# A change to a kernel

A Trainium2 kernel in raw Bass. Each change is traced through the code before it is run; then its result is given, and at the end why.

## The inputs

From the reference program:

~~~python
D_MODEL = 1024
BATCH = 1
SEQ = 256
DEPTH = 1
DEC_BATCH = 1
DEC_SEQ = 64
PAST_LEN = 128
CHUNK = 64
A_HEADS = 8
A_DK = 128
A_DV = 128
D_A = A_HEADS * A_DK
D_B = D_MODEL // 2
CONV_K = 31
N_EXPERTS = 16
N_GROUPS = 4
EXP_PER_GROUP = N_EXPERTS // N_GROUPS
TOP_K = 2
D_FF = D_MODEL
MASK_SCORE = -1.0e4
N_IN = 4 * D_A + 2 * D_B + 2 * D_MODEL
SPLITS = [D_A, 2 * D_A, 3 * D_A, 4 * D_A, 4 * D_A + D_B, 4 * D_A + 2 * D_B,
          4 * D_A + 2 * D_B + D_MODEL]
DN_ALPHA = (2 * DEPTH) ** 0.25
DN_BETA = (8 * DEPTH) ** -0.25
LN_EPS = 1e-5
kernel_name = "hgrn2_conformer_gated_moe_stream_step"
_drawn_inputs = setup_inputs
def setup_inputs(seed: int = 0) -> dict:
    key = jax.random.key(seed)
    ks = jax.random.split(key, 32)
    n = lambda i, s: jax.random.normal(ks[i], s, jnp.float32)
    return {
        "x_prompt": n(0, (BATCH, SEQ, D_MODEL)),
        "x_sample": n(1, (DEC_BATCH, DEC_SEQ, D_MODEL)),
        "state_hgrn": 0.3 * n(2, (DEPTH, DEC_BATCH, A_HEADS, A_DK, A_DV)),
        "state_conv": 0.5 * n(3, (DEPTH, DEC_BATCH, CONV_K - 1, D_B)),
        "ln_in_g": 1.0 + 0.05 * n(4, (D_MODEL,)),
        "ln_in_b": 0.05 * n(5, (D_MODEL,)),
        "w_in": n(6, (DEPTH, D_MODEL, N_IN)) * D_MODEL ** -0.5,
        "lb_logits": 0.5 * n(7, (DEPTH, D_A)),
        "hg_norm_g": 1.0 + 0.05 * n(8, (DEPTH, A_DV)),
        "w_o_a": n(9, (DEPTH, D_A, D_MODEL)) * (D_A ** -0.5 * DN_BETA),
        "conv_w": n(10, (DEPTH, CONV_K, D_B)) * CONV_K ** -0.5,
        "conv_b": 0.02 * n(11, (DEPTH, D_B)),
        "cn_g": 1.0 + 0.05 * n(12, (DEPTH, D_B)),
        "cn_b": 0.05 * n(13, (DEPTH, D_B)),
        "w_o_b": n(14, (DEPTH, D_B, D_MODEL)) * (D_B ** -0.5 * DN_BETA),
        "w_out": n(15, (DEPTH, D_MODEL, D_MODEL)) * (D_MODEL ** -0.5 * DN_BETA),
        "ln1_g": 1.0 + 0.05 * n(16, (DEPTH, D_MODEL)),
        "ln1_b": 0.05 * n(17, (DEPTH, D_MODEL)),
        "w_router": n(18, (D_MODEL, N_EXPERTS)) * D_MODEL ** -0.5,
        "router_bias": 0.01 * n(19, (N_EXPERTS,)),
        "w_gate_e": n(20, (DEPTH, N_EXPERTS, D_MODEL, D_FF)) * D_MODEL ** -0.5,
        "w_up_e": n(21, (DEPTH, N_EXPERTS, D_MODEL, D_FF)) * D_MODEL ** -0.5,
        "w_down_e": n(22, (DEPTH, N_EXPERTS, D_FF, D_MODEL)) * (D_FF ** -0.5 * DN_BETA),
        "ln2_g": 1.0 + 0.05 * n(23, (DEPTH, D_MODEL)),
        "ln2_b": 0.05 * n(24, (DEPTH, D_MODEL)),
    }
def setup_inputs(seed=0):
    import zlib
    import numpy as np
    out = dict(_drawn_inputs(seed))
    spreads = {}
    factors = {'state_hgrn': 6.875, 'hg_norm_g': 4.051, 'conv_b': 4.279, 'cn_g': 4.054, 'cn_b': 3.331}
    for name, (base, spread) in spreads.items():
        noise = np.random.default_rng([zlib.crc32(name.encode()), seed]).standard_normal(out[name].shape)
        drawn = base * np.exp(spread * noise) if base else spread * noise
        out[name] = __import__('jax').numpy.asarray(drawn.astype(out[name].dtype))
    for name, factor in factors.items():
        out[name] = (out[name] * factor).astype(out[name].dtype)
    return out
~~~

## The kernel

This version passes the check below. Parts that the changes do not touch are left out, as marked.

~~~python
from contextlib import ExitStack
import concourse.bass as bass
from concourse import mybir
F32 = mybir.dt.float32
F32R = mybir.dt.float32r
BF16 = mybir.dt.bfloat16
I32 = mybir.dt.int32
ALU = mybir.AluOpType
ACT = mybir.ActivationFunctionType
AX_X = mybir.AxisListType.X
P = 128
D = 1024
KT = D // P
SEQ, DEC = 256, 64
T = SEQ + DEC
HEADS = 8
DB = 512
CT = DB // P
# ... lines 19 to 21 left out
CW = UW - HALO
NE = 16
GR = 4
CAP = 64
# ... lines 26 to 29 left out
PARTS = 12
# ... lines 31 to 34 left out
TILES = [(0, 128), (128, 128), (256, 64)]
LV = [64, 32, 16, 8, 4, 2, 1]
BLK = 64
LW = 7 * BLK
# ... lines 39 to 42 left out
COFF = {"ident": 0, "reset": 128, "tri": 128 + T, "i64": 256 + T, "i16": 320 + T, "i4": 336 + T}
CWID = 340 + T
PV, PH, PG, PB, PARAMS = 0, CT * 64, CT * 64 + 9, CT * 64 + 17, CT * 64 + 25
Q0, F0, V0, G0, UA0, UB0, GA0, GB0 = 0, D, 2 * D, 3 * D, 4 * D, 4 * D + DB, 5 * D, 6 * D
def shape_constants():
    import numpy as np
    c = np.zeros((P, CWID), np.float32)
    c[:, 0:P] = np.eye(P)
    c[:, COFF["reset"]:COFF["reset"] + T] = 1.0
# ... lines 52 to 58 stand in the diff
    m = [(s // (2 * h) == t // (2 * h)) & (s % (2 * h) < h) & (t % (2 * h) >= h) for h in LV[1:]]
    m.append(s == t)
# ... lines 61 to 67 stand in the diff
OB_BANKS = [3, 4, 0, 1]
class Chain:
    def __init__(self, eng, sem, per=0):
        self.eng, self.sem, self.per, self.base, self.n = eng, sem, per, 0, 0
    def turn(self, i):
        self.base, self.n = (i * self.per if self.per else 0), 0
    def __call__(self, ins):
        self.n += 1
        ins.then_inc(self.sem, 1)
        self.eng.wait_ge(self.sem, self.base + self.n)
    def end(self):
        assert self.n == self.per, (self.n, self.per)
def signal(eng, ins, sem, value):
    ins.then_inc(sem, 1)
    eng.wait_ge(sem, value)
def build(nc, a, o):
    with ExitStack() as ctx:
        def sb(name, shape, dt=F32):
            return ctx.enter_context(nc.sbuf_tensor(name, shape, dt))
        def sem(name):
            return ctx.enter_context(nc.semaphore(name))
        with ExitStack() as early:
            x_at, w_at = 8 * D, 16 * D
            split_t, split_x, _, split_w = (early.enter_context(nc.sbuf_tensor(name, [P, n], F32R)) for name, n in (
# ... lines 92 to 114 left out
        rstd3 = sb("rstd3", [P, 3])
# ... lines 116 to 120 left out
        ps = ctx.enter_context(nc.psum_tensor("ps", [P, 8, 512], F32))
# ... lines 122 to 131 left out
        i64 = cst[:, COFF["i64"]:COFF["i64"] + CAP]
        i16 = cst[:, COFF["i16"]:COFF["i16"] + NE]
        i4 = cst[:, COFF["i4"]:COFF["i4"] + GR]
        x0f, _, maskf = carve(0, 3 * D, 2 * D + DB + P, LW)
# ... lines 136 to 139 left out
        (hq, hk, hV, he, hw, hls, hb, heb, hqeb, hkde, hkT, hAM, hAS, hSA, hosq, hrs, hebl, _, hSst, hSo) = carve(
            0, 2 * T, 2 * T, 384, T, T, T, T, T, T, T, 384, 3 * LW, 384, P, T, T, 4, 892, 2 * P, 2 * P)
        two = lambda v: v.rearrange("p (b n) -> p b n", b=2)
        hq, hk, hSst, hSo, hebl = two(hq), two(hk), two(hSst), two(hSo), two(hebl)
        hV, hkT, hAS, hAM = (v.rearrange("p (b n) -> p b n", b=3) for v in (hV, hkT, hAS, hAM))
        X = [ring[:, 0, b].rearrange("p k n -> p (k n)")[:, 0:XW] for b in range(2)]
        mTf, sgbf, _, t12f, cnf, csq = carve(0, KT * T, KT * T, 2 * T, 2 * T, CT * T, CT * CW)
# ... lines 147 to 155 left out
        gb1 = gb1f.rearrange("p (g n) -> p g n", g=2)
        x1 = mid[:, 0:3 * D].rearrange("p (t n) -> p t n", t=3)
# ... lines 158 to 164 stand in the diff
        ePm, eGm, eGT = (v.rearrange("p (t n) -> p t n", t=3) for v in (ePm, eGm, eGT))
        wrt = wrt.rearrange("p (k n) -> p k n", k=KT)
        L16, S16, Z16, M16, N16, O1, O2, GT16 = (v.rearrange("p (t n) -> p t n", t=3) for v in (L16, S16, Z16, M16, N16, O1, O2, GT16))
        PS6 = PS6.rearrange("p (m s) -> p m s", s=6)
# ... lines 169 to 175 stand in the diff
        x_in = [sem(f"x_in{t}") for t in range(3)]
        setup_done, dve_step, act_step = sem("setup_done"), sem("dve_step"), sem("act_step")
# ... lines 178 to 186 left out
        wh_in = [sem(f"wh_in{b}") for b in range(2)]
# ... lines 188 to 194 stand in the diff
            sem(n) for n in ("cmean_done", "cdiff_ready", "csq_ready", "cvar_done", "crs_ready", "cz_ready", "cn_ready"))
# ... lines 196 to 199 left out
        mix_done, var1, rstd1, x1_ready, x1T_done, x1T_sb = (sem(n) for n in ("mix_done", "var1", "rstd1", "x1_ready", "x1T_done", "x1T_sb"))
        yacc_ready = sem("yacc_ready")
        logit_done, lmax_ready, lexp_ready, chosen, pos_done, routed = (
# ... lines 203 to 209 stand in the diff
        w_ob_k = a["w_o_b"][0].rearrange("(k p) n -> p k n", p=P)
        def column(tiles, c):
            return tiles[bass.ds(c, 1)].rearrange("o p n -> (o p) n")
# ... lines 213 to 219 left out
        SLOT, PC = 8 * D, D
        xhF, xh = parts(split_x, 0, KT * T)
        _, xl = parts(split_x, KT * T, KT * T)
        whF, wh = parts(split_w, 0, 3 * PC)
        _, wl = parts(split_w, 3 * PC, 3 * PC)
# ... lines 225 to 247 left out
        def _(sp):
# ... lines 249 to 261 left out
            def load_state(i, b):
                sp.dma_start(hSst[:, b, :], a["state_hgrn"][0, 0, bass.ds(2 * i + b, 1)].rearrange("o p n -> (o p) n")).then_inc(st_in[b], 16)
# ... lines 264 to 280 left out
            with sp.Fori(1, 4) as i:
                for b in range(2):
                    sp.wait_ge(h["v_done"], 2 * i + b - 1)
                    load_head(i, b)
                    sp.wait_ge(h["so_ready"], 2 * i + b - 1)
# ... lines 286 to 312 left out
            sp.dma_start(gb1[:, 0, :], bcast(a["ln1_g"][0], D)).then_inc(gb1_in, 16)
            sp.dma_start(gb1[:, 1, :], bcast(a["ln1_b"][0], D)).then_inc(gb1_in, 16)
            sp.wait_ge(cn_ready, 8)
            sp.dma_start(g2, bcast(a["ln2_g"][0], D)).then_inc(gb2_in, 16)
            experts = [a[n] for n in ("w_gate_e", "w_up_e", "w_down_e")]
            def load_group(i, g):
                src = experts[g % PARTS // 4]
                sp.dma_start(wslot[:, g % SLOTS, :], column(src, 4 * (2 * i + g // PARTS) + g % 4)).then_inc(group_in[g % SLOTS], 16)
# ... lines 321 to 330 left out
            sp.dma_start(rb, bcast(a["router_bias"], NE)).then_inc(router_in, 16)
# ... lines 332 to 334 left out
            sp.dma_start(b2, bcast(a["ln2_b"][0], D)).then_inc(gb2_in, 16)
# ... lines 336 to 338 left out
            with sp.Fori(1, PAIRS // 2) as i:
                for g in range(2 * PARTS):
                    sp.wait_ge(e["group_used"], 2 * PARTS * i + g - SLOTS + 1)
                    load_group(i, g)
            sp.wait_ge(routed, 1)
            more = sp.value_load(flag[0:1, :], min_val=0, max_val=1)
            with sp.If(more != 0):
                with sp.Fori(1, ROUNDS) as r:
                    with sp.Fori(0, PAIRS // 2) as i:
# ... lines 348 to 353 stand in the diff
                sp.wait_ge(y_ready, t + 1)
                dst = o["y_prompt"][0, t0:t0 + c] if t < 2 else o["y_sample"][0]
                sp.dma_start(dst, yacc[0:c, t, :]).then_inc(y_stored, 16)
            sp.wait_ge(y_stored, 48)
        @block.tensor
        def _(pe):
            def mm(out, lhsT, rhs, start, stop):
                return pe.matmul(out, lhsT, rhs, start=start, stop=stop)
            def to_features(src, ready, done, copied, banks, first=0, end=3):
                for t in range(first, end):
                    n = TILES[t][1]
                    pe.wait_ge(ready, t + 1)
                    for hf in range(2):
                        bank = banks[2 * t + hf]
                        if bank in banks[:2 * t + hf]:
                            pe.wait_ge(copied, banks.index(bank) + 1)
                        for k in range(4):
                            last = pe.transpose(ps[:, bank, k * P:k * P + n], src[0:n, t, (4 * hf + k) * P:(4 * hf + k + 1) * P], ident[0:n, 0:n])
                        last.then_inc(done, 1)
            pe.wait_ge(ident_in, 16)
            for t, (ready, value) in enumerate(((x0_mid, 2), (x0_ready, 1), (x0_ready, 2))):
                t0, n = TILES[t]
                pe.wait_ge(ready, value)
# ... lines 377 to 403 left out
            def cur_q(i, b, first, after_rms):
# ... lines 405 to 407 left out
                if after_rms:
                    pe.wait_ge(h["rstd_ready"], 2 * i + b - 1)
# ... lines 410 to 415 left out
            def cur_v(i, b, first):
                pe.wait_ge(wh_in[b], i * 48 + (16, 48)[b])
                if not first:
                    pe.wait_ge(h["v_sb"], 2 * i + b)
# ... lines 420 to 422 left out
            def levels(i, b, first):
                n1 = 2 * i + b
                pe.wait_ge(h["xr_ready"], n1 + 1)
                pe.wait_ge(h["xk_ready"], n1 + 1)
                if not first:
                    pe.wait_ge(h["am_ready"], 2 * n1)
                    pe.wait_ge(h["ac_ready"], n1)
# ... lines 430 to 443 left out
            def prev_kT(i, b, first):
                pe.wait_ge(h["kdec_ready"], 2 * i + b + 1)
                if not first:
                    pe.wait_ge(h["so_ready"], 2 * i + b)
# ... lines 448 to 450 left out
            def prev_states(i, b):
                n1 = 2 * i + b
                pe.wait_ge(h["kT_sb"], n1 + 1)
                pe.wait_ge(h["v_sb"], n1 + 1)
# ... lines 455 to 457 left out
            def prev_out(i, b, first):
                n1 = 2 * i + b
                if not first:
                    pe.wait_ge(h["o_out"], n1 + 1)
# ... lines 462 to 474 stand in the diff
                pe.wait_ge(h["q_sb"], n1 + 2)
                pe.wait_ge(h["osq_ready"], n1 + 1)
                mm(ps[:, 1, 0:T], ones, hosq, True, True).then_inc(h["rms_done"], 1)
            def head_turn(cur, prev, pprev, first=False, first_prev=False):
# ... lines 479 to 512 left out
            pe.wait_ge(h["rstd_ready"], 7)
            conv_gate(0)
            pe.wait_ge(h["am_ready"], 16)
            conv_value(1)
            prev_out(3, 1, False)
            pe.wait_ge(h["v_sb"], 8)
            conv_gate(1)
            pe.wait_ge(h["osq_ready"], 8)
            pe.wait_ge(h["ac_ready"], 8)
            mm(ps[:, 4, 0:T], ones, hosq, True, True).then_inc(h["rms_done"], 1)
            conv_value(2)
            pe.wait_ge(h["so_ready"], 8)
# ... lines 525 to 529 left out
            pe.wait_ge(h["o_out"], 9)
# ... lines 531 to 586 left out
            for t, (t0, n) in enumerate(TILES):
                for k in range(KT):
                    for hf in range(2):
                        last = mm(ps[0:n, 2 * t + hf, :], mT[:, k, t0:t0 + n], so[:, k, hf * 512:hf * 512 + 512], k == 0, k == KT - 1)
                    if k == 0:
# ... lines 592 to 597 stand in the diff
            def logits(t):
                t0, n = TILES[t]
                pe.wait_ge(x1T_sb, 2 * t + 2)
                for k in range(KT):
# ... lines 602 to 614 stand in the diff
            mm(ps[:, 0, 2 * NE:3 * NE], ones, rt[:, 1, 1, :], False, True).then_inc(pos_done, 1)
# ... lines 616 to 622 stand in the diff
                    for hf in range(2):
# ... lines 624 to 627 left out
            def group(g, i):
                pe.wait_ge(group_in[g % SLOTS], 16 * (2 * PARTS // SLOTS) * i + 16 * (g // SLOTS) + 16)
            def gather(n, b, y_used):
                pe.wait_ge(e["pick_ready"], n + 1)
                if y_used is not None:
                    pe.wait_ge(e["y_added"], y_used)
# ... lines 634 to 644 stand in the diff
                for g in range(PARTS * b + 4, PARTS * b + 8):
                    group(g, i)
                    both(2, eXT[b], g).then_inc(e["group_used"], 1)
            def hidden_T(n):
# ... lines 649 to 652 left out
                pe.wait_ge(e["gpick_ready"], n + 1)
# ... lines 654 to 662 left out
            def scatter(n):
                pe.wait_ge(e["eos_ready"], n + 1)
                pe.wait_ge(e["eGT_sb"], n + 1)
                for t, (_, c) in enumerate(TILES):
                    for hf in range(2):
                        j = 2 * t + hf
                        if j >= 2:
                            pe.wait_ge(e["y_added"], 6 * n + j - 1)
                        mm(ps[0:c, 4 + j % 2, :], eGT[:, t, 0:c], eos[:, hf * 512:hf * 512 + 512], True, True).then_inc(e["y_done"], 1)
# ... lines 672 to 676 left out
            def last_scatter(n):
                pe.wait_ge(e["eos_ready"], n + 1)
                for t, (_, c) in enumerate(TILES):
                    for hf in range(2):
                        mm(ps[0:c, 2 * t + hf, :], eGT[:, t, 0:c], eos[:, hf * 512:hf * 512 + 512], False, True).then_inc(e["y_done"], 1)
            def expert_pair(i, b, begin=False, end=False):
# ... lines 683 to 690 left out
                if end:
# ... lines 692 to 694 left out
                    pe.wait_ge(e["y_added"], 6 * n)
# ... lines 696 to 701 stand in the diff
                expert_pair(i, 0)
                expert_pair(i, 1)
            expert_pair(PAIRS // 2 - 1, 0)
            expert_pair(PAIRS // 2 - 1, 1, end=True)
# ... lines 706 to 715 left out
            with pe.If(more != 0):
# ... lines 717 to 720 left out
                pe.wait_ge(e["y_added"], 6 * PAIRS * ROUNDS)
                pe.wait_ge(e["eos_ready"], PAIRS * ROUNDS)
                for t, (_, c) in enumerate(TILES):
                    for hf in range(2):
                        last = mm(ps[0:c, 2 * t + hf, :], ident[0:c, 0:c], yacc[0:c, t, hf * 512:hf * 512 + 512], True, True)
                last.then_inc(e["y_back"], 1)
        @block.scalar
        def _(act):
            step = Chain(act, act_step)
# ... lines 730 to 739 stand in the diff
                        act.wait_ge(done, 2 * t + hf + 1)
                        src = ps[:, banks[2 * t + hf], :].rearrange("p (k n) -> p k n", k=4)[:, :, 0:n]
                        signal(act, act.activation(dst[:, 4 * hf:4 * hf + 4, t0:t0 + n], src, ACT.Copy), copied, 2 * t + hf + 1)
            cc = Chain(act, h["hc_act"], 6)
            pc = Chain(act, h["hp_act"], 1)
# ... lines 745 to 840 left out
            def prev_cross(i, b, first):
                n = 2 * i + b
                act.wait_ge(h["am_ready"], 2 * n + 1)
# ... lines 844 to 846 left out
            def prev_sa(i, b, first):
                n = 2 * i + b
                act.wait_ge(h["s_done"], n + 1)
                if not first:
                    act.wait_ge(h["so_ready"], n)
                    act.wait_ge(h["o_done"], n)
                signal(act, act.activation(hSA, ps[:, 7, 0:P], ACT.Copy), h["sa_sb"], n + 1)
            def prev_square(i, b, first):
                n = 2 * i + b
                act.wait_ge(h["o_done"], n + 1)
                if not first:
                    act.wait_ge(h["rms_done"], n)
                signal(act, act.activation(hosq, ps[:, 6, 0:T], ACT.Square), h["osq_ready"], n + 1)
            def store_states(i, b):
                n = 2 * i + b
                act.wait_ge(h["so_ready"], n + 1)
                for s, name in enumerate(("new_hgrn_prompt", "new_hgrn_sample")):
                    act.dma_start(o[name][0, 0, bass.ds(n, 1)].rearrange("o p n -> (o p) n"), hSo[:, s, :]).then_inc(h["so_stored"], 16)
            def pprev_rms(i, b, bank=1):
                n = 2 * i + b
                act.wait_ge(h["rms_done"], n + 1)
                act.wait_ge(h["o_out"], n + 1)
# ... lines 869 to 958 left out
            act.wait_ge(h["so_stored"], 256)
# ... lines 960 to 973 left out
            for t in range(3):
                rstd_of(var1, rstd1, step, t)
            copy_features(x1T, x1T_done, x1T_sb, X1_BANKS)
            act.wait_ge(lmax_ready, 1)
            signal(act, act.activation(L16, L16, ACT.Exp), lexp_ready, 1)
            act.wait_ge(x1_ready, 3)
# ... lines 980 to 986 stand in the diff
                signal(act, act.activation(ehs, ps[:, 0:2, :].rearrange("p b n -> p (b n)"), ACT.Silu), e["silu_ready"], n + 1)
# ... lines 988 to 992 left out
            def down_copy(n):
                act.wait_ge(e["group_used"], PARTS * n + 12)
# ... lines 995 to 1009 left out
            with act.Fori(0, PAIRS // 2 - 1) as i:
                expert_pair(i, 0)
# ... lines 1012 to 1034 stand in the diff
                pool.wait_ge(h["b_ready"], n + 1)
                for lv, hs in enumerate(LV):
# ... lines 1037 to 1039 left out
                    ins = pool.tensor_tensor(xv, bv[:, :, hs - 1:hs].to_broadcast([P, w // (2 * hs), hs]), bv[:, :, 0:hs], ALU.subtract)
# ... lines 1041 to 1043 left out
            def key_side(i, b):
# ... lines 1045 to 1047 left out
                for lv, hs in enumerate(LV):
# ... lines 1049 to 1051 left out
                    ins = pool.tensor_tensor(xv, xv, kv, ALU.mult)
                    if lv < 6:
                        cc(ins)
                signal(pool, ins, h["xk_ready"], n + 1)
                cc.end()
# ... lines 1057 to 1084 stand in the diff
            head_turn((0, 1), (0, 0), True)
            with pool.Fori(1, 4) as i:
# ... lines 1087 to 1090 left out
        def _(dve):
            step = Chain(dve, dve_step)
# ... lines 1093 to 1095 left out
            step(dve.memset(ones, 1.0))
            signal(dve, dve.memset(uc[:, :, 0:HALO], 0.0), setup_done, 1)
# ... lines 1098 to 1107 stand in the diff
            def mean0(t, n):
                signal(dve, dve.bn_aggr(mv[0:n, t, :], stats[0:n, t, :, :].rearrange("p s n -> p (s n)")), var0, t + 1)
            def normal0(t, n):
                dve.wait_ge(rstd0, t + 1)
                signal(dve, dve.tensor_scalar(x0[0:n, t, :], x0[0:n, t, :], mv[0:n, t, 0:1], rstd3[0:n, t:t + 1], ALU.subtract, ALU.mult), x0_ready, t)
# ... lines 1113 to 1148 left out
            dve.wait_ge(mask_in, 16)
# ... lines 1150 to 1155 stand in the diff
            def forget_in(i, b, first):
                n = 2 * i + b
                cc.turn(n)
# ... lines 1159 to 1168 left out
            def level_decay(i, b):
                n = 2 * i + b
                for lv, hs in enumerate(LV):
# ... lines 1172 to 1174 left out
                    ins = dve.tensor_tensor(xv[:, :, hs:2 * hs], bv[:, :, hs:2 * hs], bv[:, :, hs - 1:hs].to_broadcast([P, w // (2 * hs), hs]), ALU.subtract)
# ... lines 1176 to 1178 left out
            def query_side(i, b):
# ... lines 1180 to 1182 left out
                for lv, hs in enumerate(LV):
# ... lines 1184 to 1186 left out
                    ins = dve.tensor_tensor(xv, xv, qv, ALU.mult)
# ... lines 1188 to 1200 left out
            def level_mask(i, b, first):
                n = 2 * i + b
                dve.wait_ge(h["a_done"], 2 * n + 1)
                if not first:
                    dve.wait_ge(h["as_ready"], 2 * n - 1)
                wide = mask.rearrange("p (o n) -> p o n", o=1).to_broadcast([P, 2, LW])
                signal(dve, dve.tensor_tensor(hAM[:, 0:2, :], ps[:, 4:6, 0:LW], wide, ALU.mult), h["am_ready"], 2 * n + 1)
            def last_mask(i, b, first):
                n = 2 * i + b
                dve.wait_ge(h["a_done"], 2 * n + 2)
# ... lines 1211 to 1216 stand in the diff
                dve.wait_ge(h["sa_sb"], n + 1)
                if not first:
                    dve.wait_ge(h["so_stored"], 32 * n)
                pc(dve.scalar_tensor_tensor(hSo[:, 0, :], hSA, hebl[:, b, 0:1], ps[:, 7, P:2 * P], ALU.mult, ALU.add))
                dve.wait_ge(st_in[b], i * 16 + 16)
                signal(dve, dve.scalar_tensor_tensor(hSo[:, 1, :], hSst[:, b, :], hebl[:, b, 1:2], ps[:, 7, 2 * P:3 * P], ALU.mult, ALU.add), h["so_ready"], n + 1)
                pc.end()
            def pprev_out(i, b):
                n = 2 * i + b
                dve.wait_ge(h["rstd_exp"], n + 1)
                signal(dve, dve.scalar_tensor_tensor(oT[:, bass.ds(n, 1), :].rearrange("p o n -> p (o n)"), ps[:, 6, 0:T], hv[:, 8:9], hrs, ALU.mult, ALU.mult), h["o_out"], n + 2)
            def head_turn(cur, nxt, prev, pprev, first=False, first_prev=False):
                forget_in(*cur, first or first_prev)
                level_decay(*cur)
# ... lines 1231 to 1236 stand in the diff
                    w_low(*nxt, 0)
                if prev:
                    prev_final(*prev, first_prev)
                if first:
                    w_low(*nxt, 1)
                query_side(*cur)
# ... lines 1243 to 1252 left out
            head_turn((3, 0), (3, 1), (2, 1), (2, 0))
# ... lines 1254 to 1259 stand in the diff
            def conv_gate(c):
                b = c % 2
                vc(dve.tensor_copy(uc[:, c, HALO + SEQ:2 * HALO + SEQ], vt[:, c, 34:64]))
                dve.wait_ge(sgu_ready, c + 1)
                vc(dve.tensor_tensor(uc[:, c, HALO:HALO + SEQ], ps[:, U_BANKS[c][0], 0:SEQ], sgu[:, b, 0:SEQ], ALU.mult))
                signal(dve, dve.tensor_tensor(uc[:, c, 2 * HALO + SEQ:UW], ps[:, U_BANKS[c][0], SEQ:T], sgu[:, b, SEQ:T], ALU.mult), u_ready, c + 1)
# ... lines 1266 to 1326 left out
            for c in range(CT):
                ins = dve.tensor_tensor(cT[:, c, :], cT[:, c, :], crs, ALU.subtract)
# ... lines 1329 to 1334 left out
            for c in range(CT):
                ins = dve.tensor_tensor(cT[:, c, :], cT[:, c, :], crs, ALU.mult)
# ... lines 1337 to 1342 left out
            for d in range(KT):
                dve.wait_ge(yb_done, d + 1)
                step(dve.tensor_tensor(t12[:, d % 2, :], ps[:, OB_BANKS[d % 4], 0:T], sgb[:, d, :], ALU.mult))
                signal(dve, dve.tensor_tensor(mT[:, d, :], mT[:, d, :], t12[:, d % 2, :], ALU.add), mb_ready, d + 1)
            def stats1(t, n):
                dve.wait_ge(mix_done, t + 1)
# ... lines 1349 to 1355 stand in the diff
            apply1(0, 128)
# ... lines 1357 to 1404 left out
            signal(dve, dve.memset(rt[64:128, 1, 2, :], 0.0), chosen, 1)
            step(dve.tensor_tensor(O1, O1, O2, ALU.add))
            step(dve.tensor_tensor(GT16, O1, S16, ALU.mult))
            step(dve.tensor_reduce(mx, GT16, AX_X, ALU.add))
            step(dve.reciprocal(mx, mx))
# ... lines 1410 to 1446 stand in the diff
                dve.wait_ge(e["silu_ready"], n + 1)
                signal(dve, dve.tensor_tensor(eh, ehs, ps[:, 2:4, :].rearrange("p b n -> p (b n)"), ALU.mult), e["eh_ready"], n + 1)
# ... lines 1449 to 1451 left out
            def add_outputs(n):
                for t, (_, c) in enumerate(TILES):
                    for hf in range(2):
                        j = 2 * t + hf
                        dve.wait_ge(e["y_done"], 6 * n + j + 1)
                        yv = yacc[0:c, t, hf * 512:hf * 512 + 512]
                        signal(dve, dve.tensor_tensor(yv, yv, ps[0:c, 4 + j % 2, :], ALU.add), e["y_added"], 6 * n + j + 1)
# ... lines 1459 to 1488 left out
            expert_pair(PAIRS // 2 - 1, 1, end=True)
            dve.wait_ge(gb2_in, 32)
# ... lines 1491 to 1499 stand in the diff
                    for hf in range(2):
                        signal(dve, dve.tensor_copy(yacc[0:c, t, hf * 512:hf * 512 + 512], ps[0:c, 2 * t + hf, :]), e["y_added"], 6 * (PAIRS - 1) + 2 * t + hf + 1)
                with dve.Fori(1, ROUNDS) as r:
                    dve.tensor_scalar(rt[:, 0], rt[:, 0], float(-CAP), None, ALU.add).then_inc(h["round"], 1)
                    with dve.Fori(0, PAIRS // 2) as i:
                        dve.wait_ge(h["round"], r)
                        late_pair(i, r, 0)
                        late_pair(i, r, 1)
# ... lines 1508 to 1515 stand in the diff
        "w_up_e", "w_down_e", "ln2_g", "ln2_b"]
_OUTS = [("y_prompt", (1, SEQ, D)), ("y_sample", (1, DEC, D)), ("new_hgrn_prompt", (1, 1, HEADS, P, P)), ("new_conv_prompt", (1, 1, HALO, DB)),
# ... lines 1518 to 1545 left out
~~~

## The check

Each version is built for the chip and then run in the instruction-level simulator with its race detector on. The run must end, and the outputs must be finite and agree with the reference within bounds. A version can fail by a data race, a semaphore race, a deadlock, NaN or inf, wrong values, a read of memory that it has not written, or a refusal by the build. The simulator fills memory that was never written with NaN and refuses most reads of bytes that still belong to an earlier tile.

## Change 1, to the kernel above

~~~diff
--- before.py
+++ after.py
@@ -52,7 +52,7 @@
     for t0, _ in TILES:
         c[:, COFF["reset"] + t0] = 0.0
     c[:, COFF["tri"]:COFF["tri"] + P] = np.triu(np.ones((P, P)), 1)
-    c[:, COFF["i64"]:COFF["i64"] + CAP] = np.arange(CAP)
+    c[:, COFF["i64"]:COFF["i64"] + CAP] = np.arange(1, CAP + 1)
     c[:, COFF["i16"]:COFF["i16"] + NE] = np.arange(NE)
     c[:, COFF["i4"]:COFF["i4"] + GR] = np.arange(GR)
     s, t = np.arange(P)[:, None] % BLK, np.arange(BLK)[None, :]
@@ -61,7 +61,7 @@
     return c, np.stack(m, 1).reshape(P, LW).astype(np.float32)
 X_COPIES = ("T1", "T3", "L0", "L1", "T6", "L2", "L3", "L4", "L5", "L6", "L7")
 X1_BANKS = [6, 7, 0, 1, 2, 3]
-LOGIT_BANKS = [6, 7, 4]
+LOGIT_BANKS = [6, 7, 0]
 U_BANKS = [(0, 1), (2, 3), (5, 7), (1, 3)]
 GATE_BANKS = [4, 6, 7, 3]
 OA_BANKS = [0, 1, 2, 5]
@@ -158,7 +158,7 @@
         g2 = mid[:, 3 * D:4 * D]
         x1T = xT
         b2, yaccf, wrt, rb, L16, S16, Z16, M16, N16, O1, O2, GT16, PS6, G3, G4, rt, cur, cnt, cnti, eXT0, ehs, eh, ehT, eos, ePm, eGm, eGT = carve(
-            0, D, 3 * D, KT * NE, NE, *[48] * 8, 72, 24, 24, 144, 18, 20, 4, KT * P, D, D, KT * P, D, 384, 384, 384)
+            0, D, 3 * D, KT * NE, NE, *[48] * 8, 72, 24, 24, 144, 12, 20, 4, KT * P, D, D, KT * P, D, 384, 384, 384)
         yacc = yaccf.rearrange("p (t n) -> p t n", t=3)
         eXT = [v.rearrange("p (k n) -> p k n", k=KT) for v in (eXT0, xT[:, :, :].rearrange("p k n -> p (k n)")[:, 0:KT * P])]
         ehT = ehT.rearrange("p (k n) -> p k n", k=KT)
@@ -169,7 +169,7 @@
         G3 = G3.rearrange("p (t g) -> p t g", t=6)
         G4 = G4.rearrange("p (t g) -> p t g", t=6)
         rt = rt.rearrange("p (w t n) -> p w t n", w=3, t=3)
-        cur = cur.rearrange("p (w t e) -> p w t e", w=3, t=3)
+        cur = cur.rearrange("p (w t e) -> p w t e", w=2, t=3)
         flag = cnti[:, 0:1].bitcast(I32)
         const_in, ident_in, mask_in, params_in = (sem(n) for n in ("const_in", "ident_in", "mask_in", "params_in"))
         wf_in, wq_in = sem("wf_in"), sem("wq_in")
@@ -188,7 +188,7 @@
         st_in = [sem(f"st_in{b}") for b in range(2)]
         names = ("f_done q_done v_done ls_ready w_ready k_ready b_ready dr_ready dl_ready E_ready q_sb ac_ready "
                  "kde_ready xr_ready xk_ready a_done am_ready as_ready qeb_ready kdec_ready kT_done kT_sb s_done sa_sb o_done "
-                 "osq_ready rms_done rstd_ready rstd_exp o_out so_ready so_stored hc_dve hp_dve hc_act hp_act hc_pool hp_pool v_sb round")
+                 "osq_ready rms_done rstd_ready rstd_exp o_out so_ready so_stored hc_dve hp_dve hc_act hp_act hc_pool hp_pool fold_ready v_sb round")
         h = {n: sem(n) for n in names.split()}
         tailT_done, tail_stored = sem("tailT_done"), sem("tail_stored")
         cmean_done, cdiff_ready, csq_ready, cvar_done, crs_ready, cz_ready, cn_ready = (
@@ -203,7 +203,7 @@
             sem(n) for n in ("logit_done", "lmax_ready", "lexp_ready", "chosen", "pos_done", "routed"))
         group_in = [sem(f"group_in{g}") for g in range(SLOTS)]
         names = ("group_used pick_ready gpick_ready eXT_done eXT_a eXT_b eGT_done eGT_sb silu_ready eh_ready ehT_done ehT_a ehT_b "
-                 "eos_ready y_done y_added pick_step gpick_step y_back")
+                 "eos_ready y_done y_added pick_step y_back")
         e = {n: sem(n) for n in names.split()}
         var2, rstd2, y_ready, y_stored = (sem(n) for n in ("var2", "rstd2", "y_ready", "y_stored"))
         w_in_c, w_oa_c, w_out_k = a["w_in"], a["w_o_a"], a["w_out"]
@@ -348,6 +348,7 @@
                         for g in range(2 * PARTS):
                             sp.wait_ge(e["group_used"], PARTS * PAIRS * r + 2 * PARTS * i + g - SLOTS + 1)
                             load_group(i, g)
+                sp.wait_ge(y_ready, 6)
             sp.wait_ge(tail_stored, 32)
             sp.wait_ge(h["so_stored"], 256)
             for t, (t0, c) in enumerate(TILES):
@@ -462,13 +463,12 @@
                 pe.wait_ge(st_in[b], i * 16 + 16)
                 pe.wait_ge(h["qeb_ready"], n1 + 1)
                 pe.wait_ge(h["sa_sb"], n1 + 1)
-                pe.wait_ge(h["as_ready"], 2 * n1 + 1)
+                pe.wait_ge(h["as_ready"], 2 * n1 + 2)
                 pe.wait_ge(h["ac_ready"], n1 + 1)
                 mm(ps[:, 6, 0:128], hV[:, 0, :], hAS[:, 0, :], True, True)
                 mm(ps[:, 6, 128:256], hSA, hqeb[:, 128:256], True, False)
                 mm(ps[:, 6, 128:256], hV[:, 1, :], hAS[:, 1, :], False, True)
                 mm(ps[:, 6, 256:320], hSst[:, b, :], hqeb[:, 256:320], True, False)
-                pe.wait_ge(h["as_ready"], 2 * n1 + 2)
                 mm(ps[:, 6, 256:320], hV[0:64, 2, :], hAS[0:64, 2, 0:64], False, True).then_inc(h["o_done"], 1)
             def rms(i, b):
                 n1 = 2 * i + b
@@ -592,6 +592,8 @@
                         for kk in range(KT):
                             mm(ps[0:n, 2 * t + kk // 4, (kk % 4) * P:(kk % 4) * P + P], xT[:, kk, t0:t0 + n], alI, False, False)
                 last.then_inc(mix_done, 1)
+                if t == 1:
+                    to_features(x1, x1_ready, x1T_done, x1T_sb, X1_BANKS, 0, 1)
             def keep_busy(count):
                 for _ in range(count):
                     mm(ps[:, 2, :], ident, x1[:, 0, 0:512], True, True)
@@ -602,13 +604,12 @@
                     last = mm(ps[0:n, LOGIT_BANKS[t], 0:NE], x1T[:, k, t0:t0 + n], wrt[:, k, :], k == 0, k == KT - 1)
                 last.then_inc(logit_done, 1)
             pe.wait_ge(router_in, 32)
-            to_features(x1, x1_ready, x1T_done, x1T_sb, X1_BANKS, 0, 2)
-            keep_busy(2)
+            to_features(x1, x1_ready, x1T_done, x1T_sb, X1_BANKS, 1, 2)
             logits(0)
+            logits(1)
             to_features(x1, x1_ready, x1T_done, x1T_sb, X1_BANKS, 2, 3)
-            logits(1)
             logits(2)
-            keep_busy(8)
+            keep_busy(6)
             pe.wait_ge(chosen, 1)
             mm(ps[:, 0, 0:3 * NE], tri, rt[:, 1].rearrange("p t n -> p (t n)"), True, False)
             mm(ps[:, 0, NE:3 * NE], ones, rt[:, 1, 0:1, :].to_broadcast([P, 2, NE]), False, False)
@@ -616,7 +617,7 @@
             for s in range(3):
                 last = mm(ps[:, 1, 0:NE], ones, rt[:, 1, s, :], s == 0, s == 2)
             last.then_inc(pos_done, 1)
-            keep_busy(2)
+            keep_busy(1)
             def both(bank, lhs, g):
                 for kk in range(2):
                     k = 2 * (g % 4) + kk
@@ -634,11 +635,14 @@
                 for k in range(KT):
                     for t in range(3):
                         last = mm(ps[:, 4 + k // 4, (k % 4) * P:(k % 4) * P + P], x1[:, t, k * P:k * P + P], ePm[:, t, :], t == 0, t == 2)
-                last.then_inc(e["eXT_done"], 1)
+                    if k % 4 == 3:
+                        last.then_inc(e["eXT_done"], 1)
             def gate(n, i, b):
-                pe.wait_ge(e["eXT_a"], n + 1)
-                pe.wait_ge(e["eXT_b"], n + 1)
                 for g in range(PARTS * b, PARTS * b + 4):
+                    if g % PARTS == 0:
+                        pe.wait_ge(e["eXT_a"], n + 1)
+                    if g % PARTS == 2:
+                        pe.wait_ge(e["eXT_b"], n + 1)
                     group(g, i)
                     both(0, eXT[b], g).then_inc(e["group_used"], 1)
             def up(i, b):
@@ -696,6 +700,7 @@
                     sums_back()
                 down(n, i, b)
             gather(0, 0, None)
+            pe.wait_ge(routed, 1)
             expert_pair(0, 0, begin=True)
             expert_pair(0, 1)
             with pe.Fori(1, PAIRS // 2 - 1) as i:
@@ -730,10 +735,10 @@
             act.dma_start(params[:, :], a["params"]).then_inc(params_in, 16)
             act.preload_act_table_set("natural_log_exp_and_others")
             act.wait_ge(setup_done, 1)
-            def rstd_of(var, ready, ch, t):
-                act.wait_ge(var, t + 1)
+            def rstd_of(var, ready, ch, t, before=0):
+                act.wait_ge(var, before + t + 1)
                 ch(act.activation(rstd3[:, t:t + 1], mv[:, t, 1:2], ACT.Ln, bias=eps1[:, :]))
-                signal(act, act.activation(rstd3[:, t:t + 1], rstd3[:, t:t + 1], ACT.Exp, scale=-0.5), ready, t + 1)
+                signal(act, act.activation(rstd3[:, t:t + 1], rstd3[:, t:t + 1], ACT.Exp, scale=-0.5), ready, before + t + 1)
             def copy_features(dst, done, copied, banks):
                 for t, (t0, n) in enumerate(TILES):
                     for hf in range(2):
@@ -980,7 +985,7 @@
             for t, (_, n) in enumerate(TILES):
                 signal(act, act.activation(yacc[0:n, t, :], x1[0:n, t, :], ACT.Copy, scale=ALPHA), yacc_ready, t + 1)
             def gather_copy(n, b):
-                act.wait_ge(e["eXT_done"], n + 1)
+                act.wait_ge(e["eXT_done"], 2 * n + 1)
                 signal(act, act.activation(eXT[b][:, 0:4, :], ps[:, 4, :].rearrange("p (k n) -> p k n", k=4), ACT.Copy), e["eXT_a"], n + 1)
             def gate_silu(n):
                 act.wait_ge(e["group_used"], PARTS * n + 4)
@@ -1012,23 +1017,26 @@
                 expert_pair(i, 1)
             expert_pair(PAIRS // 2 - 1, 0)
             expert_pair(PAIRS // 2 - 1, 1, end=True)
+            act.preload_act_table_set("natural_log_exp_and_others")
+            for t in range(3):
+                rstd_of(var2, rstd2, step, t)
             more = act.value_load(flag[0:1, :], min_val=0, max_val=1)
             with act.If(more != 0):
+                act.preload_act_table_set("silu_and_others")
                 with act.Fori(1, ROUNDS) as r:
                     with act.Fori(0, PAIRS // 2) as i:
                         late_pair(PAIRS // 2 * r + i, 0)
                         late_pair(PAIRS // 2 * r + i, 1)
-                act.wait_ge(var2, 6)
-            act.preload_act_table_set("natural_log_exp_and_others")
-            for t in range(3):
-                rstd_of(var2, rstd2, step, t)
+                act.preload_act_table_set("natural_log_exp_and_others")
+                for t in range(3):
+                    rstd_of(var2, rstd2, step, t, 3)
         @block.gpsimd
         def _(pool):
             pool.wait_ge(wf_in, 16)
             pool.wait_ge(whi_ready, 1)
             signal(pool, pool.tensor_tensor(piece(wl, 0), sh[:, 0, 0].rearrange("p k n -> p (k n)"), piece(whF, 0), ALU.subtract), wlo_ready, 1)
             cc = Chain(pool, h["hc_pool"], 12)
-            pc = Chain(pool, h["hp_pool"], 5)
+            pc = Chain(pool, h["hp_pool"], 1)
             def key_decay(i, b):
                 n = 2 * i + b
                 cc.turn(n)
@@ -1057,28 +1065,18 @@
             def level_sums(i, b, first):
                 n = 2 * i + b
                 pc.turn(n)
-                pool.wait_ge(h["am_ready"], 2 * n + 1)
-                am = hAM[:, 0:2, :]
+                pool.wait_ge(h["fold_ready"], n + 1)
                 if not first:
                     pool.wait_ge(h["o_done"], n)
-                pc(pool.tensor_tensor(am[:, :, 0:3 * BLK], am[:, :, 0:3 * BLK], am[:, :, 4 * BLK:LW], ALU.add))
-                pc(pool.tensor_tensor(am[:, :, 0:2 * BLK], am[:, :, 0:2 * BLK], am[:, :, 2 * BLK:4 * BLK], ALU.add))
-                pc(pool.tensor_tensor(hAS[0:BLK, 0:2, 0:BLK], am[0:BLK, :, 0:BLK], am[0:BLK, :, BLK:2 * BLK], ALU.add))
-                signal(pool, pool.tensor_tensor(hAS[BLK:P, 0:2, BLK:P], am[BLK:P, :, 0:BLK], am[BLK:P, :, BLK:2 * BLK], ALU.add), h["as_ready"], 2 * n + 1)
-            def last_sums(i, b):
-                n = 2 * i + b
-                pool.wait_ge(h["am_ready"], 2 * n + 2)
-                am = hAM[0:BLK, 2, :]
-                pc(pool.tensor_tensor(am[:, 0:3 * BLK], am[:, 0:3 * BLK], am[:, 4 * BLK:LW], ALU.add))
-                pc(pool.tensor_tensor(am[:, 0:2 * BLK], am[:, 0:2 * BLK], am[:, 2 * BLK:4 * BLK], ALU.add))
-                signal(pool, pool.tensor_tensor(hAS[0:BLK, 2, 0:BLK], am[:, 0:BLK], am[:, BLK:2 * BLK], ALU.add), h["as_ready"], 2 * n + 2)
+                pc(pool.tensor_tensor(hAM[:, :, 0:2 * BLK], hAM[:, :, 0:2 * BLK], hAM[:, :, 2 * BLK:4 * BLK], ALU.add))
+                signal(pool, pool.tensor_tensor(hAS[BLK:P, 0:2, BLK:P], hAM[BLK:P, 0:2, 0:BLK], hAM[BLK:P, 0:2, BLK:2 * BLK], ALU.add), h["as_ready"], 2 * n + 1)
+                signal(pool, pool.tensor_tensor(hAS[0:BLK, :, 0:BLK], hAM[0:BLK, :, 0:BLK], hAM[0:BLK, :, BLK:2 * BLK], ALU.add), h["as_ready"], 2 * n + 2)
                 pc.end()
             def head_turn(cur, prev, first_prev=False):
                 if cur:
                     key_decay(*cur)
                 if prev:
                     level_sums(*prev, first_prev)
-                    last_sums(*prev)
                 if cur:
                     key_side(*cur)
             head_turn((0, 0), None)
@@ -1098,10 +1096,11 @@
             def norm_stats(halves, t, n, ch):
                 for hf in range(2):
                     ch(dve.bn_stats(stats[0:n, t, hf, :], halves[hf]))
-            def norm_apply(dst, src, t, n, g, b, rstd, ready, ch):
+            def norm_gain(dst, src, t, n, g, ch):
                 ch(dve.scalar_tensor_tensor(dst, src, mv[0:n, t, 0:1], g, ALU.subtract, ALU.mult))
-                dve.wait_ge(rstd, t + 1)
-                signal(dve, dve.scalar_tensor_tensor(dst, dst, rstd3[0:n, t:t + 1], b, ALU.mult, ALU.add), ready, t + 1)
+            def norm_offset(dst, t, n, b, rstd, ready, before=0):
+                dve.wait_ge(rstd, before + t + 1)
+                signal(dve, dve.scalar_tensor_tensor(dst, dst, rstd3[0:n, t:t + 1], b, ALU.mult, ALU.add), ready, before + t + 1)
             def stats0(t, n, halves):
                 for hf in halves:
                     step(dve.bn_stats(stats[0:n, t, hf, :], x0[0:n, t, hf * 512:hf * 512 + 512]))
@@ -1150,6 +1149,7 @@
             step(dve.tensor_copy(mask, maskf))
             dve.wait_ge(const_in, 16)
             step(dve.memset(hAS[BLK:P, 0:2, 0:BLK], 0.0))
+            step(dve.memset(hAM[BLK:P, 2, :], 0.0))
             signal(dve, dve.memset(hrs, 0.0), h["o_out"], 1)
             cc = Chain(dve, h["hc_dve"], 15)
             pc = Chain(dve, h["hp_dve"], 1)
@@ -1211,6 +1211,9 @@
                 if not first:
                     dve.wait_ge(h["as_ready"], 2 * n)
                 signal(dve, dve.tensor_tensor(hAM[0:BLK, 2, :], ps[0:BLK, LEVEL_BANKS[2], 0:LW], mask[0:BLK, :], ALU.mult), h["am_ready"], 2 * n + 2)
+            def level_fold(i, b):
+                n = 2 * i + b
+                signal(dve, dve.tensor_tensor(hAM[:, :, 0:3 * BLK], hAM[:, :, 0:3 * BLK], hAM[:, :, 4 * BLK:LW], ALU.add), h["fold_ready"], n + 1)
             def prev_final(i, b, first):
                 n = 2 * i + b
                 pc.turn(n)
@@ -1231,6 +1234,7 @@
                 if prev:
                     level_mask(*prev, first_prev)
                     last_mask(*prev, first_prev)
+                    level_fold(*prev)
                 if pprev:
                     pprev_out(*pprev)
                 if nxt:
@@ -1254,6 +1258,7 @@
             head_turn((3, 1), None, (3, 0), (2, 1))
             level_mask(3, 1, False)
             last_mask(3, 1, False)
+            level_fold(3, 1)
             pprev_out(3, 0)
             u_low(1)
             vc = Chain(dve, conv_step)
@@ -1349,7 +1354,8 @@
                 norm_stats([ps[0:n, 2 * t, :], ps[0:n, 2 * t + 1, :]], t, n, step)
                 signal(dve, dve.bn_aggr(mv[0:n, t, :], stats[0:n, t, :, :].rearrange("p s n -> p (s n)")), var1, t + 1)
             def apply1(t, n):
-                norm_apply(x1[0:n, t, :], ps[0:n, 2 * t:2 * t + 2, :].rearrange("p b n -> p (b n)"), t, n, gb1[0:n, 0, :], gb1[0:n, 1, :], rstd1, x1_ready, step)
+                norm_gain(x1[0:n, t, :], ps[0:n, 2 * t:2 * t + 2, :].rearrange("p b n -> p (b n)"), t, n, gb1[0:n, 0, :], step)
+                norm_offset(x1[0:n, t, :], t, n, gb1[0:n, 1, :], rstd1, x1_ready)
             step(dve.memset(x1[DEC:P, 2, :], 0.0))
             dve.wait_ge(gb1_in, 32)
             stats1(0, 128)
@@ -1410,37 +1416,28 @@
             step(dve.tensor_tensor(rt[:, 2], GT16, b3(mx), ALU.mult))
             step(dve.memset(rt[64:128, 2, 2, :], 0.0))
             dve.wait_ge(pos_done, 1)
-            step(dve.tensor_copy(rt[:, 0], ps[:, 0, 0:3 * NE].rearrange("p (t n) -> p t n", t=3)))
+            step(dve.scalar_tensor_tensor(rt[:, 0], ps[:, 0, 0:3 * NE].rearrange("p (t n) -> p t n", t=3), 1.0, rt[:, 1], ALU.add, ALU.mult))
             def count():
                 dve.wait_ge(pos_done, 2)
                 step(dve.tensor_reduce(cnt[:, 4:5], ps[:, 1, 0:NE], AX_X, ALU.max))
                 step(dve.tensor_scalar(cnt[:, 5:6], cnt[:, 4:5], float(CAP), None, ALU.is_gt))
                 signal(dve, dve.tensor_copy(flag, cnt[:, 5:6]), routed, 1)
-            pk = Chain(dve, e["pick_step"], 6)
-            gk = Chain(dve, e["gpick_step"], 5)
+            pk = Chain(dve, e["pick_step"], 1)
+            def slot_of(v):
+                return v.rearrange("p t (m o) -> p t m o", o=1).to_broadcast([P, 3, 2, CAP])
+            slots_wide = i64.rearrange("p (a b n) -> p a b n", a=1, b=1).to_broadcast([P, 3, 2, CAP])
+            pm4, gm4 = (v.rearrange("p t (m n) -> p t m n", m=2) for v in (ePm, eGm))
             def picks(n, p):
                 pk.turn(n)
-                pk(dve.tensor_copy(cur, rt[:, :, :, bass.ds(2 * p, 2)]))
-                for t in range(3):
-                    for m in range(2):
-                        ins = dve.tensor_scalar(ePm[:, t, 64 * m:64 * m + 64], i64, cur[:, 0, t, m:m + 1], cur[:, 1, t, m:m + 1], ALU.is_equal, ALU.mult)
-                        if (t, m) != (2, 1):
-                            pk(ins)
-                signal(dve, ins, e["pick_ready"], n + 1)
+                pk(dve.tensor_copy(cur, rt[:, 0:3:2, :, bass.ds(2 * p, 2)]))
+                signal(dve, dve.tensor_tensor(pm4, slots_wide, slot_of(cur[:, 0]), ALU.is_equal), e["pick_ready"], n + 1)
                 pk.end()
             def gate_picks(n, used=None):
-                gk.turn(n)
                 if used is not None:
                     dve.wait_ge(e["eGT_done"], used)
-                for t in range(3):
-                    for m in range(2):
-                        ins = dve.tensor_scalar(eGm[:, t, 64 * m:64 * m + 64], i64, cur[:, 0, t, m:m + 1], cur[:, 2, t, m:m + 1], ALU.is_equal, ALU.mult)
-                        if (t, m) != (2, 1):
-                            gk(ins)
-                signal(dve, ins, e["gpick_ready"], n + 1)
-                gk.end()
+                signal(dve, dve.tensor_tensor(gm4, pm4, slot_of(cur[:, 1]), ALU.mult), e["gpick_ready"], n + 1)
             def gather_copy(n, b):
-                dve.wait_ge(e["eXT_done"], n + 1)
+                dve.wait_ge(e["eXT_done"], 2 * n + 2)
                 signal(dve, dve.tensor_copy(eXT[b][:, 4:8, :], ps[:, 5, :].rearrange("p (k n) -> p k n", k=4)), e["eXT_b"], n + 1)
             def hidden(n):
                 dve.wait_ge(e["group_used"], PARTS * n + 8)
@@ -1491,9 +1488,24 @@
             def stats2(t, n, ch, round_done):
                 norm_stats([ps[0:n, 2 * t, :], ps[0:n, 2 * t + 1, :]], t, n, ch)
                 signal(dve, dve.bn_aggr(mv[0:n, t, :], stats[0:n, t, :, :].rearrange("p s n -> p (s n)")), var2, 3 * round_done + t + 1)
-            for t, (_, c) in enumerate(TILES):
+            def gain2(t, c, ch):
+                norm_gain(yacc[0:c, t, :], ps[0:c, 2 * t:2 * t + 2, :].rearrange("p b n -> p (b n)"), t, c, g2[0:c, :], ch)
+            def offset2(t, c, before=0):
+                norm_offset(yacc[0:c, t, :], t, c, b2[0:c, :], rstd2, y_ready, before)
+            def scattered(t):
                 dve.wait_ge(e["y_done"], 6 * (PAIRS - 1) + 2 * t + 2)
-                stats2(t, c, step, 0)
+            scattered(0)
+            stats2(0, 128, step, 0)
+            gain2(0, 128, step)
+            scattered(1)
+            stats2(1, 128, step, 0)
+            offset2(0, 128)
+            gain2(1, 128, step)
+            scattered(2)
+            stats2(2, 64, step, 0)
+            offset2(1, 128)
+            gain2(2, 64, step)
+            offset2(2, 64)
             more = dve.value_load(flag[0:1, :], min_val=0, max_val=1)
             with dve.If(more != 0):
                 for t, (_, c) in enumerate(TILES):
@@ -1508,8 +1520,8 @@
                 dve.wait_ge(e["y_back"], 1)
                 for t, (_, c) in enumerate(TILES):
                     stats2(t, c, vc, 1)
-            for t, (_, c) in enumerate(TILES):
-                norm_apply(yacc[0:c, t, :], ps[0:c, 2 * t:2 * t + 2, :].rearrange("p b n -> p (b n)"), t, c, g2[0:c, :], b2[0:c, :], rstd2, y_ready, step)
+                    gain2(t, c, vc)
+                    offset2(t, c, 3)
 _SMALL = ["ln_in_g", "ln_in_b", "lb_logits", "hg_norm_g", "conv_w", "conv_b", "cn_g", "cn_b", "state_conv"]
 _INS = ["x_prompt", "x_sample", "state_hgrn", "state_conv", "ln_in_g", "ln_in_b", "w_in", "lb_logits", "hg_norm_g", "w_o_a",
         "conv_w", "conv_b", "cn_g", "cn_b", "w_o_b", "w_out", "ln1_g", "ln1_b", "w_router", "router_bias", "w_gate_e",
~~~

### Trace

1. Hunks in order.
- Constants: `i64` holds 1..64, not 0..63.
- `LOGIT_BANKS[2]` goes from 4 to 0.
- Carve: `cur` shrinks from 18 to 12 floats; later tiles move down 24 bytes.
- Semaphores: `fold_ready` in, `gpick_step` out.
- SP: `y_ready` 6 awaited inside the If.
- PE `prev_out`: one `as_ready` wait, at 2*n1+2.
- PE mix: transposes of x1 tile 0 (banks 6, 7) follow mix tile 1. Logits reordered; `keep_busy` trimmed.
- PE gather: `eXT_done` raised twice per pair; gate splits its waits; a `routed` wait is added.
- ACT: `rstd_of` takes `before`; the final rstd moves ahead of the If and is repeated in it.
- Pool: level sums use one fold and three ops, `hp_pool` per 1.
- DVE: norm split into gain and offset; `hAM[BLK:P,2]` memset; `level_fold`; slots offset by 1; picks as one broadcast op; early final norm.

2. Slot numbering. `tri` is strictly upper, so the matmul gives the exclusive count. `rt[:, 0]` = (pos+1)*chosen: the first chosen token has 1, an unchosen one 0. `i64` spans 1..64, so 0 never matches, and the old multiply by `cur[:, 1]` is not needed. In a late round `rt[:, 0]` loses 64: slot 65 becomes 1, slot 64 becomes 0, unchosen becomes -64. Rows 64..127 of tile 2 have chosen 0 by the memset, hence slot 0. `scalar_tensor_tensor` takes one PSUM input and one SBUF input, within the one-PSUM-tensor limit of the Trainium skill's PSUM page. Values agree.

3. Picks shapes. `rt[:, 0:3:2, :, ds(2p,2)]` is [P,2,3,2], taking w=0 and w=2; `cur` is [P,2,3,2] in 12 floats. `slots_wide`, `slot_of(cur[:, 0])` and `pm4` are all [P,3,2,64]. `gate_picks` multiplies `pm4` by `cur[:, 1]`, which is now the weight rt[:,2]. `pk` is called once per turn against per=1. Could `ePm` change before `gate_picks(n)` reads it? The old form read `cur`, which the next `picks` also overwrites, so that order was already required of the same DVE queue. Both signals wait on their own increments, which covers the same-engine read-after-write.

4. `ePm` against PE's gather. DVE `gather_copy` waits for 2n+2, raised at k=7, the last matmul reading `ePm`. ACT waits for 2n+1, raised at k=3, when bank 4 is complete. For n=0 these are 1 and 2; for n=1, 3 and 4. ACT reads bank 4 while PE writes bank 5: different banks.

5. Gate. `k = 2*(g%4)+kk`: g%12 of 0 and 1 read k 0..3 (`eXT_a`), 2 and 3 read 4..7 (`eXT_b`, waited at 2). Gate now overwrites banks 0-1 before it has DVE's `eXT_b`. Who reads those on DVE? `count()` reads bank 1 for `routed`; the added `pe.wait_ge(routed, 1)` orders it. `rt[:, 0]`'s read of bank 0 precedes `pick_ready`. Could the `routed` wait deadlock? The `count()` call is left out. The passing version protected bank 1 from gate only through `eXT_a`/`eXT_b`, which places `count()` before DVE's first `eXT_b`, and that needs only the gather already issued. In later pairs `silu` reads banks 0-1 before DVE's hidden product, whose `eh_ready` feeds the transposed hidden state; that wait line itself is left out.

6. Level sums arithmetic. DVE fold: blocks 0,1,2 += 4,5,6. Pool: blocks 0,1 += 2,3. Then 0+1: all seven levels once. `hAM[BLK:P,2]` is memset and `last_mask` writes only 0:BLK, so it stays zero across turns and is never unwritten. `pc` is called once, matching per=1; for n=7 the wait value is 8.

7. Race on `hAM`? `level_mask(n)` still waits only `as_ready >= 2n-1`, which is now raised after the op on partitions 64..127. The next Pool op reads `hAM[0:BLK, :, ...]`, blocks 0 and 1 included, and raises 2n. At n=1 that wait is 1, while Pool may still be reading toward 2: a suspect. The other wait is `a_done >= 2n+1`. PE `levels(n)` waits `xk_ready >= n+1`, raised in Pool's `key_side(n)`. Pool's turn for cur=n runs `level_sums(n-1)` first, and `signal` makes Pool wait for `as_ready` 2n before `key_side`. So the chain as_ready 2n, xk_ready, a_done, `level_mask` holds for each n; the suspicion fails.

8. Cycle in that turn? Pool waits `fold_ready` n from DVE's fold of prev; the fold needs `a_done` of prev, whose xr and xk came in the earlier turn. DVE's `query_side(cur)` comes later. No cycle. The tail adds `level_fold(3,1)`, so `fold_ready` reaches 8. `hAS` is rewritten only after `o_done`, and PE waits 2*n1+2 before reading.

9. The new memset covers carve offsets 5184..5632. `x0f` ends at 3072 and `maskf` starts at 5760, so neither is hit; whatever lines 136-139 place in that gap is left out.

10. Mix. PE at t==1 waits `x1_ready` 1: it needs `mix_done` 1, `var1` 1, `rstd1` 1, and gb1, whose load precedes SP's `cn_ready` wait. DVE calls `stats1(0)` and then `apply1(0)`. Nothing there needs mix tile 2. `x1T = xT` is still read by mix tile 2; does ACT overwrite it? ACT finishes three `rstd_of(var1)` before `copy_features`, so `mix_done` 3 comes first. Banks 6, 7 hold no mix output.

11. Logits. Bank 6 is written after `x1T_sb` 2, bank 7 after 4, bank 0 after 6; bank 0's transposes were copied at 3. The pos matmul reuses bank 0 after `chosen`. DVE's logit reads are left out. `keep_busy` writes bank 2 after `x1T_sb` 6, when that bank has been copied.

12. Final norm. `scattered(0)` awaits 6*(PAIRS-1)+2, then banks 0-1 are read while PE writes 2..5. Does `gain2` overwrite `yacc` under `sums_back`? That precedes `down` and the last scatter on PE, and matmuls complete in program order by the Trainium skill's TensorE page, so `y_done` covers it. `offset2(t)` awaits `rstd2` t+1; ACT needs only `var2` t+1. If `more`, `yacc` is restored from intact PSUM sums, `var2`, `rstd2` and `y_ready` run 4..6, and SP holds until 6. Otherwise SP reads after 1, 2, 3. `step` and `vc` are not used after the If.

13. Weighing. Every suspicion closed on printed lines. The riskiest new access is Pool's second `hAS` op reading `hAM[0:BLK]` beyond `as_ready` 2n-1, closed by `pe.wait_ge(h["xk_ready"], n1 + 1)`. Residual doubt lies in the unprinted gap tiles, the logit reads and the call site of `count()`. The forecast is a pass.

Verdict before the run: it passes the check (chance of passing: 77 in 100).

### Result

The version passed the check. It also gave the right result on a Trainium2 chip.

## Why change 1 passed

A near version failed with a data race:

~~~text
PsumBankConflict: PSUM bank conflict (core 0): PE WRITE(ps) and the earlier DVE READ(ps) both use PSUM bank 1, partitions 0-31, and nothing orders them: the earlier instruction is DVE instruction #544 and engine PE is only synchronized with DVE instructions through #543.
Prior Instruction I-6146 : DVE TensorReduce wait:S[pos_done]>=2 out=[dt.float32@ar_set+4904:[[11950, 128], [1, 1]]] in=[dt.float32@ps_set+512:[[4096, 128], [1, 16]]] op=AluOpType.max axis=AxisListType.X  update:S[dve_step]++1
[cut]
~~~

From that version to this one:

~~~diff
--- before.py
+++ after.py
@@ -701,4 +701,5 @@
                 down(n, i, b)
             gather(0, 0, None)
+            pe.wait_ge(routed, 1)
             expert_pair(0, 0, begin=True)
             expert_pair(0, 1)
~~~

The place that the near version breaks is PSUM bank 1 at the first gate. DVE's `count()` reads it: `step(dve.tensor_reduce(cnt[:, 4:5], ps[:, 1, 0:NE], AX_X, ALU.max))`. PE's `both(0, eXT[b], g)` overwrites banks 0 and 1. Before the change `gate` awaited `eXT_a` and `eXT_b` ahead of its first matmul, and `eXT_b` comes from DVE. Change 1 moves the `eXT_b` wait to `g % PARTS == 2`, so of the two copies the first two parts await `eXT_a` alone, an ACT signal that says nothing of the DVE read.

`pe.wait_ge(routed, 1)` restores the order: `routed` is raised by the flag copy, after `count()`'s reduce has completed through `step`.

The near version lacks exactly that line. Its message pairs a PE write to bank 1 with DVE #544, the `TensorReduce` that waits for `pos_done` 2, and says PE is synchronized with DVE only through #543, likely the pick that raises `pick_ready`. The rule, from message and PSUM page alike: two engines on one bank and quadrant need an order between them.

The trace in hindsight. The forecast was right. Step 5 decided it: it named `count()`'s read of bank 1, saw that the split `eXT_b` wait no longer covers it, and closed it with the added wait. Nothing in steps 1 to 12 is recounted false: the turn chain of step 7 and the values of steps 4, 6, 9 and 12 hold.

Step 13 ranked the `hAM` reuse as riskiest; the near run points to bank 1 instead. Its sentence "Every suspicion closed on printed lines" was too strong, since step 5 closed the deadlock question by inference about a call that is left out, and the same step 13 lists unprinted lines as residual doubt. Step 5's placing of `count()` and its no-deadlock argument rested on a left-out call site; the message now puts the reduce just after the last DVE instruction PE knew of, and the pass settles the deadlock. Step 3's pick order, step 9's gap and step 11's logit reads also rested on left-out lines; the pass found no fault there.

To carry over. When a wait on two engines' copies is split so that the first matmuls follow only one of them, list what else the dropped wait ordered, in particular the other engine's reads of the PSUM banks that those matmuls overwrite.
